# A change to a kernel

A Trainium2 kernel in Tile. Each change is traced through the code before it is run; then its result is given, and at the end why.

## The inputs

From the reference program:

~~~python
D_MODEL = 2048
BATCH = 1
SEQ = 256
DEPTH = 2
CHUNK = 64
N_MIXERS = 2
N_HEADS = 16
HEAD_DIM = D_MODEL // N_HEADS
Q_BLOCK = 128
SGU_CHUNK = 128
SGU_WIDTH = D_MODEL
SGU_GROUPS = 16
SGU_GROUP_DIM = SGU_WIDTH // SGU_GROUPS
D_FF = 4 * D_MODEL
N_FOX = (DEPTH + 1) // 2
N_SGU = DEPTH // 2
EPS = 1e-6
NEG_INF = -1e30
kernel_name = "fox_gmlp_interleaved_hybrid"
_drawn_inputs = setup_inputs
def setup_inputs(seed: int = 0) -> dict:
    key = jax.random.key(seed)
    ks = jax.random.split(key, 20)
    f32 = jnp.float32
    d_in = D_MODEL ** -0.5
    x = jax.random.normal(ks[0], (BATCH, SEQ, D_MODEL), f32)
    g_mix = 1.0 + 0.05 * jax.random.normal(ks[1], (DEPTH, D_MODEL), f32)
    g_mlp = 1.0 + 0.05 * jax.random.normal(ks[2], (DEPTH, D_MODEL), f32)
    fox_w_in = d_in * jax.random.normal(ks[3], (N_FOX, D_MODEL, 3 * D_MODEL + N_HEADS), f32)
    fox_b_f = jnp.linspace(2.0, 6.0, N_HEADS, dtype=f32)[None, :] + 0.1 * jax.random.normal(ks[4], (N_FOX, N_HEADS), f32)
    fox_g_q = 1.0 + 0.05 * jax.random.normal(ks[5], (N_FOX, HEAD_DIM), f32)
    fox_g_k = 1.0 + 0.05 * jax.random.normal(ks[6], (N_FOX, HEAD_DIM), f32)
    fox_w_out = d_in * jax.random.normal(ks[7], (N_FOX, D_MODEL, D_MODEL), f32)
    sgu_w_in = d_in * jax.random.normal(ks[8], (N_SGU, D_MODEL, 2 * SGU_WIDTH), f32)
    sgu_b_in = 0.02 * jax.random.normal(ks[9], (N_SGU, 2 * SGU_WIDTH), f32)
    sgu_g_v = 1.0 + 0.05 * jax.random.normal(ks[10], (N_SGU, SGU_GROUPS, SGU_GROUP_DIM), f32)
    sgu_w_s = 0.5 * SGU_CHUNK ** -0.5 * jax.random.normal(ks[11], (N_SGU, SGU_GROUPS, SGU_CHUNK, SGU_CHUNK), f32)
    sgu_b_s = 1.0 + 0.1 * jax.random.normal(ks[12], (N_SGU, SGU_GROUPS, SGU_CHUNK), f32)
    sgu_w_out = SGU_WIDTH ** -0.5 * jax.random.normal(ks[13], (N_SGU, SGU_WIDTH, D_MODEL), f32)
    mlp_w1 = d_in * jax.random.normal(ks[14], (DEPTH, D_MODEL, D_FF), f32)
    mlp_w2 = 0.5 * D_FF ** -0.5 * jax.random.normal(ks[15], (DEPTH, D_FF, D_MODEL), f32)
    return {"x": x, "g_mix": g_mix, "g_mlp": g_mlp,
            "fox_w_in": fox_w_in, "fox_b_f": fox_b_f, "fox_g_q": fox_g_q, "fox_g_k": fox_g_k, "fox_w_out": fox_w_out,
            "sgu_w_in": sgu_w_in, "sgu_b_in": sgu_b_in, "sgu_g_v": sgu_g_v, "sgu_w_s": sgu_w_s, "sgu_b_s": sgu_b_s, "sgu_w_out": sgu_w_out,
            "mlp_w1": mlp_w1, "mlp_w2": mlp_w2}
def setup_inputs(seed=0):
    import zlib
    import numpy as np
    out = dict(_drawn_inputs(seed))
    spreads = {}
    factors = {'fox_g_q': 3.941, 'fox_g_k': 4.481, 'sgu_b_in': 5.017, 'sgu_g_v': 6.966}
    for name, (base, spread) in spreads.items():
        noise = np.random.default_rng([zlib.crc32(name.encode()), seed]).standard_normal(out[name].shape)
        drawn = base * np.exp(spread * noise) if base else spread * noise
        out[name] = __import__('jax').numpy.asarray(drawn.astype(out[name].dtype))
    for name, factor in factors.items():
        out[name] = (out[name] * factor).astype(out[name].dtype)
    return out
~~~

## The kernel

This version passes the check below. Parts that the changes do not touch are left out, as marked.

~~~python
from contextlib import ExitStack
from itertools import chain, islice
import concourse.bass as bass
import concourse.tile as tile
from concourse import mybir
from concourse.masks import make_identity
F32 = mybir.dt.float32
F32R = mybir.dt.float32r
AF = mybir.ActivationFunctionType
ALU = mybir.AluOpType
AX = mybir.AxisListType
P = 128
D = 2048
S = 256
NT = S // P
KB = D // P
HEADS = 16
HD = D // HEADS
DFF = 4 * D
NSL = 512
GH = 4
EPS = 1e-6
NEG_INF = -1e30
C_GMIX0, C_GMLP0, C_GMIX1, C_GMLP1 = 0, 16, 32, 48
C_GQ, C_GK, C_GV, C_BU, C_BF = 64, 65, 66, 82, 98
N_PAR = 114
HALF = 1024
STAGE_BUFS = 4
SPLIT_BUFS = 4
SPLIT_AHEAD = 3
LOAD_AHEAD = SPLIT_AHEAD + STAGE_BUFS - 1
MC = 8
class Build:
# ... lines 34 to 40 stand in the diff
        self.split = {}
        self.staged = {}
    def load(self, i):
        if i >= len(self.halves) or i in self.staged or callable(self.halves[i]):
            return
        st = self.p_stage.tile([P, HALF], F32, name="w_stage")
        self.staged[i] = st
        src = self.halves[i]
        for sl in self.pieces(i):
            self.nc.sync.dma_start(out=st[:, sl], in_=src[:, sl])
    def sum_up(self, i):
        for fn in self.sums.get(i, ()):
            fn()
    def split_hi(self, i):
# ... lines 55 to 58 left out
        hi = self.p_split.tile([P, HALF], F32R, name="w_hi", bufs=SPLIT_BUFS + 1)
        self.split[i] = [hi, None]
        for sl in self.pieces(i):
            self.nc.scalar.copy(out=hi[:, sl], in_=self.staged[i][:, sl])
    def split_lo(self, i):
        if i >= len(self.halves):
            return
        st, hi = self.staged[i], self.split[i][0]
        lo = self.split[i][1] = self.p_split.tile([P, HALF], F32R, name="w_lo")
        for sl in self.pieces(i):
            self.nc.vector.tensor_tensor(out=lo[:, sl], in0=st[:, sl], in1=hi[:, sl].bitcast(F32), op=ALU.subtract)
    def pieces(self, i):
        n = 2 if i < 2 else 1
        w = HALF // n
# ... lines 73 to 103 stand in the diff
        nc = self.nc
        hi, lo = self.split[i]
        o = getattr(self, opnd)
        ws = slice((kb % 8) * P, (kb % 8 + 1) * P)
        nc.tensor.matmul(out=acc, lhsT=hi[:, ws], rhs=o[:, kb, :, :].rearrange("p a s -> p (a s)"),
                         start=(kb == 0), stop=False)
        nc.tensor.matmul(out=acc[:, 0:S], lhsT=lo[:, ws], rhs=o[:, kb, 0, :], start=False, stop=(kb == KB - 1))
    def chunk_w(self, src, opnd, done):
        i = len(self.halves)
        self.halves += [src[:, 0:HALF], src[:, HALF:]]
        acc = []
        for h in range(2):
            def work(h=h):
                if not acc:
# ... lines 118 to 131 stand in the diff
        r = self.small.tile([P, n], F32, name=name)
        nc.vector.tensor_scalar(out=v, in0=ss, scalar1=inv, scalar2=EPS, op0=ALU.mult, op1=ALU.add)
        nc.gpsimd.tensor_tensor(out=r, in0=v, in1=self.mhalf[:, 0:n], op=ALU.pow)
        return r
    def square_sum(self, ss, t, n):
        junk = self.tmp.tile([P, 2, S], F32, name="m_a").rearrange("p a s -> p (a s)")
        self.nc.scalar.activation(out=junk, in_=self.x[:, t, n * NSL:(n + 1) * NSL], func=AF.Square,
                                  accum_out=ss[:, t, n:n + 1])
    def total_rsqrt(self, ss, key):
        tot = self.small.tile([P, NT], F32, name="tot_" + key)
        self.nc.vector.tensor_reduce(out=tot, in_=ss, axis=AX.X, op=ALU.add)
        self.r[key] = self.rsqrt(tot, NT, 1.0 / D, "r_" + key)
# ... lines 144 to 146 left out
    def put_scaled(self, src, gcol, kb):
        nc = self.nc
        g = self.par[:, gcol + kb:gcol + kb + 1]
        hi, lo = self.H[:, kb, 0, :], self.H[:, kb, 1, :]
        nc.scalar.activation(out=hi, in_=src, func=AF.Copy, scale=g)
        nc.vector.scalar_tensor_tensor(out=lo, in0=src, scalar=g, in1=hi.bitcast(F32), op0=ALU.mult, op1=ALU.subtract)
# ... lines 153 to 156 left out
    def residual(self, n, acc, scale, out=False):
        nc = self.nc
        for t in range(NT):
            w = NSL // 2 if out and n == 3 else NSL
            for a in range(0, NSL, w):
                c0 = n * NSL + a
                xs, part = self.x[:, t, c0:c0 + w], acc[t][:, a:a + w]
# ... lines 164 to 168 left out
                if out:
                    nc.sync.dma_start(out=self.out[t * P:(t + 1) * P, c0:c0 + w], in_=xs)
    def next_norm(self, n, step, gcol, key):
        nc = self.nc
        if n == 0:
            self.ss[key] = self.small.tile([P, NT, 4], F32, name="ss_" + key)
        for t in range(NT):
            self.square_sum(self.ss[key], t, n)
        def transposes():
            for i in range(2):
                ps = self.aux()
# ... lines 180 to 184 left out
                for j in range(2):
                    self.put_scaled(ps[:, j * S:(j + 1) * S], gcol, 4 * n + 2 * i + j)
            if n == 3:
                self.total_rsqrt(self.ss[key], key)
        return transposes
# ... lines 190 to 198 stand in the diff
                if u == 0:
                    last[g, w] = self.unit_x(src, "H", lambda acc, step, done=done: self.at(
                        step + 3, lambda: done(acc, step + 3)))
                else:
                    last[g, w] = self.unit_x(src, "H", done)
            s = last[g, 1] + (8 if g == 0 else 5)
            self.at(last[g, 1] + 3, self.fox_mask)
            self.at(s, lambda g=g: self.fox_scores(g, 0))
            self.at(s + 1, lambda g=g: self.fox_scores(g, 1))
            self.at(s + 1, lambda g=g: self.fox_softmax(g))
            self.at(s + 5, lambda g=g: self.fox_pT(g, 0))
# ... lines 210 to 220 stand in the diff
        nc = self.nc
        ss = self.small.tile([P, NT, 4], F32, name="ss_mix0")
        for t in range(NT):
            nc.sync.dma_start(out=self.x[:, t, :], in_=self.ins["x"][:, t * D:(t + 1) * D])
# ... lines 225 to 229 left out
        self.at(8, stats)
    def fox_f(self):
        nc = self.nc
# ... lines 233 to 239 stand in the diff
            self.put_parts(wf, f[:, :, 0, :], f[:, :, 1, :])
            i = self.ident[0:2 * HEADS, :]
            nc.vector.tensor_tensor(out=sel, in0=i[:, 0:HEADS], in1=i[:, HEADS:2 * HEADS], op=ALU.add)
        def products():
            ps = self.aux()
            for kb in range(KB):
                nc.tensor.matmul(out=ps[0:2 * HEADS, :], lhsT=f[:, kb, :, :].rearrange("p a h -> p (a h)"),
                                 rhs=self.H[:, kb, :, :].rearrange("p a s -> p (a s)"),
                                 start=(kb == 0), stop=(kb == KB - 1))
            nc.scalar.copy(out=z, in_=ps[0:2 * HEADS, :])
        def by_token():
            ps = self.zf = self.aux()
            for t in range(NT):
                for a in range(2):
                    nc.tensor.matmul(out=ps[:, t * HEADS:(t + 1) * HEADS], lhsT=z[:, a * S + t * P:a * S + (t + 1) * P],
                                     rhs=sel, start=(a == 0), stop=(a == 1))
        self.at(self.now + 4, parts)
        self.at(self.now + 6, products)
        self.at(self.now + 8, by_token)
    def fox_f_gate(self):
        nc = self.nc
        n = NT * HEADS
        T = lambda name: self.small.tile([P, n], F32, name=name)
# ... lines 263 to 278 left out
    def fox_c(self):
# ... lines 280 to 286 left out
        self.c = self.small.tile([P, NT * HEADS], F32, name="c_tok")
        nc.vector.tensor_copy(out=self.c, in_=ps[:, 0:NT * HEADS])
        pt = self.aux()
        nc.tensor.matmul(out=pt[0:HEADS, 0:S], lhsT=l0, rhs=self.UO, start=True, stop=False)
        nc.tensor.matmul(out=pt[0:HEADS, P:S], lhsT=l1, rhs=U, start=False, stop=True)
        nct = self.att.tile([P, GH, P], F32, name="tt0").rearrange("p h s -> p (h s)")[0:HEADS, 0:S]
        nc.vector.tensor_scalar(out=nct, in0=pt[0:HEADS, 0:S], scalar1=-1.0, scalar2=None, op0=ALU.mult)
        nc.gpsimd.dma_start(out=self.c_dram, in_=nct)
    def fox_bias(self, g):
        nc = self.nc
        self.cb = self.att.tile([P, GH, S], F32, name="cb")
        rows = self.c_dram[g * GH:(g + 1) * GH, :].rearrange("h s -> (h s)").unsqueeze(0)
        nc.gpsimd.dma_start(out=self.cb.rearrange("p h s -> p (h s)"), in_=rows.broadcast_to([P, GH * S]))
    def fox_mask(self):
        nc, cb = self.nc, self.cb
        t0 = self.t0 = self.att.tile([P, GH, P], F32, name="tt0")
        tri = self.tri.unsqueeze(1).broadcast_to([P, GH, P])
        nc.gpsimd.tensor_tensor(out=t0, in0=cb[:, :, 0:P], in1=tri, op=ALU.add)
        nc.gpsimd.tensor_tensor(out=cb[:, :, P:S], in0=cb[:, :, P:S], in1=tri, op=ALU.add)
    def fox_qk(self, g, w, acc, step):
        nc = self.nc
# ... lines 308 to 314 stand in the diff
        nc.vector.tensor_tensor(out=sq, in0=q, in1=q, op=ALU.mult)
        ss = self.small.tile([P, NT * GH], F32, name="ss_qk")
        nc.vector.tensor_reduce(out=ss, in_=sq, axis=AX.X, op=ALU.add)
        r = self.rsqrt(ss, NT * GH, 1.0 / HD, "r_qk")
        qT = self.att.tile([P, GH, S], F32, name=nm + "T")
        setattr(self, nm + "T", qT)
        def norm():
            nc.vector.tensor_tensor(out=sq, in0=q, in1=r.unsqueeze(2).broadcast_to([P, NT * GH, HD]), op=ALU.mult)
        def transposes():
            for hp in range(2):
                ps = self.aux()
                for j in range(2):
                    for t in range(NT):
                        nc.tensor.transpose(out=ps[:, j * S + t * P:j * S + (t + 1) * P],
                                            in_=sq[:, t * GH + 2 * hp + j, :], identity=self.ident)
# ... lines 330 to 344 left out
    def fox_scores(self, g, hp):
        nc = self.nc
        if hp == 0:
            self.s = self.att.tile([P, GH, S + P], F32, name="scores")
        p0, p1 = self.aux(), self.aux()
# ... lines 350 to 363 left out
    def fox_softmax(self, g):
# ... lines 365 to 374 left out
        def norm():
            nc.vector.reciprocal(out=rden, in_=den)
            for t, sl in enumerate(parts):
                w = sl.stop - sl.start
                nc.vector.tensor_tensor(out=s[:, :, sl], in0=s[:, :, sl],
                                        in1=rden[:, t, :].unsqueeze(2).broadcast_to([P, GH, w]), op=ALU.mult)
        self.at(self.now + 2, norm)
    def fox_pT(self, g, hp):
        nc = self.nc
        if hp == 0:
            self.pT = self.att.tile([P, GH, S + P], F32, name="probsT")
        for h in (2 * hp, 2 * hp + 1):
            ps = self.aux()
# ... lines 388 to 391 left out
    def fox_av(self, g, hp):
        nc = self.nc
        ps = self.aux()
        for j in range(2):
            h = 2 * hp + j
            nc.tensor.matmul(out=ps[:, j * S:(j + 1) * S], lhsT=self.v[:, 0, h * HD:(h + 1) * HD],
                             rhs=self.pT[:, h, 0:S], start=True, stop=False)
            nc.tensor.matmul(out=ps[:, j * S + P:(j + 1) * S], lhsT=self.v[:, 1, h * HD:(h + 1) * HD],
                             rhs=self.pT[:, h, S:S + P], start=False, stop=True)
# ... lines 401 to 413 stand in the diff
        acc = []
        index = {}
        def run(parts, new):
            for c, h in new:
                index[c, h] = len(self.halves)
                self.halves.append(srcs[c][:, h * HALF:(h + 1) * HALF])
            def work():
                if not acc:
                    if late:
                        acc.extend(self.acc()[:, 0:S] for _ in range(2))
                    else:
                        bank = self.acc()
                        acc.extend((bank[:, 0:S], bank[:, S:2 * S], bank))
                for c, a, b in parts:
                    for kb in range(a, b):
                        hi, lo = self.split[index[c, kb // 8]]
                        ws = slice((kb % 8) * P, (kb % 8 + 1) * P)
                        xh, xl = self.H[:, kb, 0, :], self.H[:, kb, 1, :]
# ... lines 432 to 438 stand in the diff
            run([(0, 8, 12), (1, 0, 4)], [(0, 1)])
            yield
            run([(1, 4, 12)], [(1, 0)])
            yield
            run([(0, 12, 16), (1, 12, 16)], [(1, 1)])
        else:
            for c in range(2):
                for h in range(2):
# ... lines 447 to 453 stand in the diff
        rb2 = self.rb.unsqueeze(1).broadcast_to([P, 2, S])
        def done(acc):
            a = self.tmp.tile([P, 2, S], F32, name="m_a")
            if len(acc) == 3:
                nc.vector.scalar_tensor_tensor(out=a, in0=acc[2].rearrange("p (b s) -> p b s", s=S), scalar=0.0, in1=rb2,
                                               op0=ALU.max, op1=ALU.mult)
            else:
                for j in range(2):
                    nc.vector.scalar_tensor_tensor(out=a[:, j, :], in0=acc[j], scalar=0.0, in1=self.rb,
                                                   op0=ALU.max, op1=ALU.mult)
            nc.scalar.activation(out=a, in_=a, func=AF.Square)
            o = self.A[:, 8 * (c % 2):8 * (c % 2) + 8, :, :].rearrange("p (q k) a s -> p q k a s", q=2)[:, :, p, :, :]
            nc.scalar.copy(out=o[:, :, 0, :], in_=a)
            self.at(self.now + 1, lambda: self.quarters(c, p, a, o))
        return done
# ... lines 469 to 481 stand in the diff
    def token_r(self, key):
        nc = self.nc
        r = self.r[key]
        dg = self.tmp.tile([P, 2, S], F32, name="m_a")[:, 0, :]
        for t in range(NT):
            nc.vector.tensor_scalar(out=dg[:, t * P:(t + 1) * P], in0=self.ident, scalar1=r[:, t:t + 1], scalar2=None,
                                    op0=ALU.mult)
# ... lines 489 to 515 stand in the diff
                ("p6", "Q", 1, "b22", summed(1), ((1, n0, ALU.add),)),
                ("p7", "R", 0, "b11", summed(2), ((1, n1, ALU.subtract),)),
                ("p5", "Q", 2, "b12", summed(0), ((0, n1, ALU.subtract), (1, n1, ALU.subtract))),
# ... lines 519 to 567 stand in the diff
            acc = []
            for q in range(2):
                for h in range(2):
                    i = len(self.halves)
                    self.halves.append(self.w2_quad(l, c, n, q)[:, h * HALF:(h + 1) * HALF])
                    def work(i=i, q=q, h=h, acc=acc, n=n):
                        if not acc:
                            acc.extend(self.acc() for _ in range(NT))
                        hi, lo = self.split[i]
                        order = [(k, t) for k in range(2) for t in range(NT)]
                        for k, t in order:
                            b = 8 * (c % 2) + 4 * q + 2 * h + k
                            xh, xl = (self.A[:, b, a, t * P:(t + 1) * P] for a in range(2))
                            ws = slice(k * NSL, (k + 1) * NSL)
# ... lines 582 to 593 stand in the diff
                    yield
    def first(self, l, c):
        for p in range(4):
            b = (l * MC + c) * 8 + p
            yield from self.pair_w3([self.ins["w1"][b], self.ins["w1"][b + 4]], self.relu2(c, p), late=c == p == 0)
    @staticmethod
    def merge(a, na, b, nb):
        i = j = 0
        while i < na or j < nb:
            if j >= nb or (i < na and i * nb <= j * na):
                next(a)
                i += 1
            else:
                next(b)
                j += 1
# ... lines 609 to 616 stand in the diff
            self.SC = self.sp.tile([P, 2, 4, 4, 2, P], F32R, name="SC")
        self.at(s0, begin)
        self.at(s0 + 3, lambda: self.token_r(key))
        def ended(n, step):
            self.at(step + 2, self.next_norm(n, step, gcol, nkey))
        for _ in self.first(l, 0):
# ... lines 623 to 640 stand in the diff
                        lambda acc, step, n=n: self.sgu_v(n, acc, step))
        self.at(s0 + 14, lambda: self.token_r("mix1"))
        for kb in range(16):
            self.chunk_w(ins["sgu_u"][kb], "H", lambda acc, step, kb=kb: self.sgu_u(kb, acc, step))
        self.out_proj("sgu_out", C_GMLP1, "mlp1")
    def sgu_load(self):
        nc = self.nc
        self.end_mix()
        self.sg = self.mix()
        self.wsT = self.sg.tile([P, 16, P], F32, name="wsT")
        nc.sync.dma_start(out=self.wsT, in_=self.ins["sgu_ws"])
        self.mixT = self.sg.tile([P, 16, S], F32, name="mixT")
        self.at(self.now + 5, lambda: nc.vector.tensor_tensor(
            out=self.wsT, in0=self.wsT, in1=self.UO[:, 0:P].unsqueeze(1).broadcast_to([P, 16, P]), op=ALU.mult))
    def sgu_v(self, n, acc, step):
        nc = self.nc
        r = self.r["mix1"]
        bv = self.sg.tile([P, NSL], F32, name="bv")
        bs = self.sg.tile([P, 4, P], F32, name="bs")
        nc.scalar.dma_start(out=bv, in_=self.ins["sgu_bv"][n])
        nc.scalar.dma_start(out=bs, in_=self.ins["sgu_bs"][n])
        v = self.sg.tile([P, NT, 4, HD], F32, name="v_sg")
        sq = self.sg.tile([P, NT, 4, HD], F32, name="v_sq")
# ... lines 664 to 677 left out
        def mix():
            for gp in range(2):
                ps = self.aux()
                for j in range(2):
                    g = 2 * gp + j
                    for t in range(NT):
                        nc.tensor.matmul(out=ps[:, j * S + t * P:j * S + (t + 1) * P], lhsT=sq[:, t, g, :],
                                         rhs=self.wsT[:, 4 * n + g, :], start=True, stop=True)
                for j in range(2):
                    g = 2 * gp + j
                    gv = self.par[:, C_GV + 4 * n + g:C_GV + 4 * n + g + 1]
                    nc.vector.scalar_tensor_tensor(
                        out=self.mixT[:, 4 * n + g, :].rearrange("p (t s) -> p t s", t=NT),
                        in0=ps[:, j * S:(j + 1) * S].rearrange("p (t s) -> p t s", t=NT), scalar=gv,
                        in1=bs[:, g, :].unsqueeze(1).broadcast_to([P, NT, P]), op0=ALU.mult, op1=ALU.add)
# ... lines 693 to 695 left out
    def sgu_u(self, kb, acc, step):
        nc = self.nc
        part = self.tmp.tile([P, 2, S], F32, name="m_a")[:, 0, :]
        a = self.sg.tile([P, S], F32, name="u_a", bufs=3)
        nc.scalar.copy(out=part, in_=acc[:, S:2 * S])
        nc.vector.tensor_tensor(out=a, in0=acc[:, 0:S], in1=part, op=ALU.add)
        nc.vector.tensor_tensor(out=a, in0=a, in1=self.rb, op=ALU.mult)
        def gelu():
            nc.scalar.activation(out=a, in_=a, func=AF.Gelu_apprx_tanh, bias=self.par[:, C_BU + kb:C_BU + kb + 1])
        def gate():
            nc.vector.tensor_tensor(out=a, in0=a, in1=self.mixT[:, kb, :], op=ALU.mult)
        def parts():
            self.put_parts(a, self.A[:, kb, 0, :], self.A[:, kb, 1, :])
        self.at(step + 1, gelu)
        self.at(step + 2, gate)
        self.at(step + 3, parts)
    def run(self):
        tc, nc, ins = self.tc, self.nc, self.ins
        with ExitStack() as ctx:
            pool = lambda name, bufs, **kw: ctx.enter_context(tc.tile_pool(name=name, bufs=bufs, **kw))
            const = pool("const", 1)
            self.p_stage = pool("stage", STAGE_BUFS)
            self.p_split = pool("split", SPLIT_BUFS)
            self.small = pool("small", 1)
# ... lines 720 to 731 stand in the diff
            self.par = const.tile([P, N_PAR], F32, name="par")
            self.c_dram = dram.tile([HEADS, S], F32, name="c_dram")
            self.ident = const.tile([P, P], F32, name="ident")
            self.tri = const.tile([P, P], F32, name="tri")
            self.UO = const.tile([P, 2 * P], F32, name="UO")
            self.mhalf = const.tile([P, 8], F32, name="mhalf")
# ... lines 738 to 744 stand in the diff
            staged = [i for i, src in enumerate(self.halves) if not callable(src)]
            self.loads = {}
            for m, i in enumerate(staged):
                if m >= LOAD_AHEAD:
                    self.loads.setdefault(staged[m - STAGE_BUFS] - SPLIT_AHEAD + 1, []).append(i)
            with tc.manual_schedule():
                nc.scalar.dma_start(out=self.par, in_=ins["par"])
                nc.vector.memset(self.UO, 1.0)
                nc.vector.memset(self.mhalf, -0.5)
                xT = self.xT = self.p_a.tile([P, 2 * KB * S], F32, name="A")
                for i in range(KB // 2):
                    sl = slice(2 * i * S, 2 * (i + 1) * S)
                    nc.sync.dma_start(out=xT[:, sl], in_=ins["xT"][:, sl])
                    if i < STAGE_BUFS:
                        self.load(i)
                nc.scalar.copy(out=self.gq, in_=self.mhalf[:, 0:1])
                warm = self.aux()
# ... lines 762 to 769 left out
                for i in range(STAGE_BUFS, LOAD_AHEAD):
                    self.load(i)
                for i in range(SPLIT_AHEAD):
                    self.h_init(i)
                    self.split_hi(i)
                    self.split_lo(i)
# ... lines 776 to 784 stand in the diff
                        self.load(j)
                    if i + SPLIT_AHEAD < KB // 2:
                        self.h_init(i + SPLIT_AHEAD)
# ... lines 788 to 798 stand in the diff
    return v.reshape(n * 4, P, 4 * NSL)
def _w_chunks(w):
    n = w.shape[1] // P
    return w.reshape(KB, P, n, P).transpose(2, 1, 0, 3).reshape(n, P, KB * P)
def _lay_out(i):
    import numpy as np
    cols = lambda a: np.reshape(a, (-1, P)).T
    wi = i["fox_w_in"][0]
    qkv = wi[:, :3 * D].reshape(D, 3, 4, NSL).transpose(0, 2, 1, 3).reshape(D, 3 * D)
    sw, sb = i["sgu_w_in"][0], i["sgu_b_in"][0]
    par = [cols(i["g_mix"][0]), cols(i["g_mlp"][0]), cols(i["g_mix"][1]), cols(i["g_mlp"][1]),
           cols(i["fox_g_q"][0]), cols(i["fox_g_k"][0]), cols(i["sgu_g_v"][0]), cols(sb[:D]),
           np.broadcast_to(i["fox_b_f"][0], (P, HEADS))]
    x = i["x"][0]
    a = {
        "x": x.reshape(NT, P, D).transpose(1, 0, 2).reshape(P, NT * D),
        "xT": x.T.reshape(KB, P, S).transpose(1, 0, 2).reshape(P, KB * S),
        "par": np.concatenate(par, axis=1),
        "fox_in": _x_chunks(qkv),
        "fox_f": wi[:, 3 * D:].reshape(KB, P, HEADS).transpose(1, 0, 2).reshape(P, KB * HEADS),
        "fox_out": _x_chunks(i["fox_w_out"][0]),
# ... lines 820 to 829 left out
def kernel(**inputs):
# ... lines 831 to 835 left out
    arrays, ins = {}, {}
    for name, a in laid.items():
        arrays[f"in_{name}"] = a
        ins[name] = nc.dram_tensor(f"in_{name}", a.shape, mybir.dt.from_np(a.dtype), kind="ExternalInput").ap()
# ... lines 840 to 844 left out
~~~

## The check

Each version is built for the chip and then run in the instruction-level simulator with its race detector on. The run must end, and the outputs must be finite and agree with the reference within bounds. A version can fail by a data race, a semaphore race, a deadlock, NaN or inf, wrong values, a read of memory that it has not written, or a refusal by the build. The simulator fills memory that was never written with NaN and refuses most reads of bytes that still belong to an earlier tile. Tile gives a tile its slot at its first write; tiles of one tag take their slots in the order in which the code first writes them, while other ready work may be reordered; a deadlock over slots is found when the kernel is built. The race detector takes semaphore waits and drains, with what follows from them, as order. Queue order serves between TensorE's matmuls and transposes, except in the row-tile case below; on another engine it does not order a compute instruction's write after an earlier compute instruction's read, whatever the distance. It also counts as data races, when nothing orders them, two engines on one PSUM bank and 32-partition quadrant, reads included; two matmuls from different row tiles of one tiling mode into one bank and quadrant; and two Pool instructions in which different Q7 cores both read or both write the same 16 partitions, the cores being counted from each operand's start partition. A wait on an engine's compute instruction covers its earlier compute instructions. Most reads of SBUF or PSUM bytes last written under another tensor's name are refused, padding included.

## Change 1, to the kernel above

~~~diff
--- before.py
+++ after.py
@@ -34,7 +34,10 @@
     def __init__(self, tc, ins, out):
         self.tc, self.nc, self.ins, self.out = tc, tc.nc, ins, out
         self.halves = []
-        self.steps = []
+        self.seq = []
+        self.steps = 0
+        self.side = None
+        self.behind = {}
         self.sums = {}
         self.quads = {}
         self.tasks = {}
@@ -73,31 +76,46 @@
         return [slice(j * w, (j + 1) * w) for j in range(n)]
     def at(self, step, fn):
         self.tasks.setdefault(step, []).append(fn)
-    def unit_x(self, chunks, opnd, done, by_token=False):
+    def add(self, work, main=True):
+        self.seq.append((main, work))
+        if main:
+            self.steps += 1
+            if self.side:
+                self.side()
+    def beside(self, steps, start, count, end):
+        given = [0]
+        def side():
+            want = count * (self.steps - start) // (end - start)
+            while given[0] < min(want, count):
+                given[0] += 1
+                next(steps)
+        self.side = side
+    def no_side(self, steps):
+        self.side = None
+        assert next(steps, None) is None
+    def unit_x(self, chunks, opnd, done, k_first=0):
         nc = self.nc
         acc = []
         for c, src in enumerate(chunks):
             for h in range(2):
                 i = len(self.halves)
                 self.halves.append(src[:, h * HALF:(h + 1) * HALF])
-                def work(i=i, k0=c * 4 + h * 2):
+                def work(i=i, k0=k_first + c * 4 + h * 2):
                     if not acc:
                         acc.extend(self.acc() for _ in range(NT))
                     hi, lo = self.split[i]
                     o = getattr(self, opnd)
                     order = [(k, t) for k in range(2) for t in range(NT)]
-                    if by_token and k0 == KB - 2:
-                        order.sort(key=lambda kt: kt[1])
                     for k, t in order:
                         kb = k0 + k
                         ws = slice(k * NSL, (k + 1) * NSL)
                         xh = o[:, kb, 0, t * P:(t + 1) * P]
                         xl = o[:, kb, 1, t * P:(t + 1) * P]
-                        nc.tensor.matmul(out=acc[t], lhsT=xh, rhs=hi[:, ws], start=(kb == 0), stop=False)
+                        nc.tensor.matmul(out=acc[t], lhsT=xh, rhs=hi[:, ws], start=(kb == k_first), stop=False)
                         nc.tensor.matmul(out=acc[t], lhsT=xh, rhs=lo[:, ws], start=False, stop=False)
                         nc.tensor.matmul(out=acc[t], lhsT=xl, rhs=hi[:, ws], start=False, stop=(kb == KB - 1))
-                self.steps.append(work)
-        last = len(self.steps) - 1
+                self.add(work)
+        last = self.steps - 1
         self.at(last, lambda: done(acc, last))
         return last
     def mm_w(self, i, acc, kb, opnd):
@@ -118,14 +136,16 @@
                     acc.append(self.acc())
                 for kb in range(8 * h, 8 * h + 8):
                     self.mm_w(i + h, acc[0], kb, opnd)
-            self.steps.append(work)
-        last = len(self.steps) - 1
+            self.add(work)
+        last = self.steps - 1
         self.at(last, lambda: done(acc[0], last))
         return last
     def acc(self):
         return self.p_acc.tile([P, NSL], F32, name="acc")
     def aux(self):
         return self.p_aux.tile([P, NSL], F32, name="aux")
+    def sum_bank(self, name):
+        return self.p_sum.tile([P, NSL], F32, name=name)
     def rsqrt(self, ss, n, inv, name):
         nc = self.nc
         v = self.small.tile([P, n], F32, name=name + "_v")
@@ -190,9 +210,14 @@
     def fox(self):
         nc, ins = self.nc, self.ins
         last = {}
+        side = self.fox_out_first()
         for g in range(4):
             for w in range(3):
                 u = g * 3 + w
+                if u == 7:
+                    for p in range(4):
+                        self.at(self.steps - 3 + p, lambda p=p: self.fox_sums(p))
+                    self.beside(side, self.steps, 28, 12 * KB // 2 - 4)
                 src = [ins["fox_in"][u * 4 + c] for c in range(4)]
                 done = (lambda acc, step, g=g, w=w: self.fox_qk(g, w, acc, step)) if w < 2 else (
                     lambda acc, step, g=g: self.fox_v(g, acc, step))
@@ -210,11 +235,31 @@
             self.at(s + 6, lambda g=g: self.fox_pT(g, 1))
             self.at(s + 7, lambda g=g: self.fox_av(g, 0))
             self.at(s + 8, lambda g=g: self.fox_av(g, 1))
+        self.no_side(side)
         self.at(2, self.x_norm)
         self.at(9, self.alloc_a)
         self.at(3, self.fox_f)
         self.at(12, self.fox_f_gate)
         self.at(14, self.fox_c)
+    def fox_sums(self, p):
+        if p == 0:
+            self.SC = self.att.tile([P, 4, 4, 2, P], F32R, name="SC")
+        o = self.A[:, p:p + 5:4, :, :]
+        a = self.tmp.tile([P, 2, S], F32, name="m_a")
+        self.nc.vector.tensor_tensor(out=a, in0=o[:, :, 0, :].bitcast(F32), in1=o[:, :, 1, :].bitcast(F32), op=ALU.add)
+        s = self.tmp.tile([P, 2, S], F32, name="m_a").rearrange("p a (t s) -> p (a t) s", t=NT)
+        self.quarter_sums(a, s, self.SC[:, p, :, :, :])
+    def fox_out_first(self):
+        free = {}
+        w = self.ins["fox_out"]
+        for n in range(4):
+            def src(b, n=n):
+                q, h = int(b[1]) - 1, int(b[2]) - 1
+                return w[n * 4 + q].rearrange("p (k c) -> p k c", k=4)[:, :, h * S:(h + 1) * S]
+            yield from self.sum_unit(src, lambda q, t: (lambda k: tuple(
+                self.A[:, 4 * q + k, a, t * P:(t + 1) * P] for a in range(2))), lambda m: (lambda k: tuple(
+                    self.SC[:, k, m, a, :] for a in range(2))), (n * NSL, n * NSL + S), S, free,
+                lambda name: self.sum_bank("Q" if name == "Q" else "R"), main=False)
     def alloc_a(self):
         self.A = self.p_a.tile([P, KB, 2, S], F32R, name="A")
     def x_norm(self):
@@ -233,7 +278,7 @@
         wf = self.att.tile([P, GH, S + P], F32, name="scores").rearrange("p h s -> p (h s)")
         wf = wf[:, 0:KB * HEADS].rearrange("p (k h) -> p k h", h=HEADS)
         nc.sync.dma_start(out=wf, in_=self.ins["fox_f"].rearrange("p (k h) -> p k h", h=HEADS))
-        f = self.att.tile([P, KB, 2, HEADS], F32R, name="f_parts")
+        f = self.att.tile([P, KB, 2, HEADS], F32R, name="tt0")
         sel = self.small.tile([2 * HEADS, HEADS], F32, name="sel")
         z = self.att.tile([P, GH, S + P], F32, name="probsT").rearrange("p h s -> p (h s)")[0:2 * HEADS, 0:2 * S]
         def parts():
@@ -308,7 +353,8 @@
         r0 = self.r["mix0"]
         nm = "qk"[w]
         q = self.att.tile([P, NT * GH, HD], F32, name="qk_nat")
-        sq = self.att.tile([P, NT * GH, HD], F32, name="qk_sq")
+        sq = self.att.tile([P, GH, S + P], F32, name="scores").rearrange("p h s -> p (h s)")
+        sq = sq[:, 0:NT * GH * HD].rearrange("p (n d) -> p n d", d=HD)
         for t in range(NT):
             nc.scalar.activation(out=q[:, t * GH:(t + 1) * GH, :].rearrange("p h d -> p (h d)"), in_=acc[t],
                                  func=AF.Copy, scale=r0[:, t:t + 1])
@@ -401,13 +447,13 @@
         kb = g * GH + 2 * hp
         src = ps.rearrange("p (h s) -> p h s", s=S)
         self.put_parts(src, self.A[:, kb:kb + 2, 0, :], self.A[:, kb:kb + 2, 1, :])
-    def out_proj(self, name, gcol, key):
+    def out_proj(self, name, gcol, key, first=0):
         for n in range(4):
             def done(acc, step, n=n):
                 self.residual(n, acc, None)
                 tr = self.next_norm(n, step, gcol, key)
                 self.at(step + (2 if n < 3 else 1), tr)
-            self.unit_x([self.ins[name][n * 4 + c] for c in range(4)], "A", done)
+            self.unit_x([self.ins[name][n * 4 + c] for c in range(first, 4)], "A", done, first * 4)
     def pair_w3(self, srcs, done, late=False):
         nc = self.nc
         i = len(self.halves)
@@ -432,7 +478,7 @@
                         nc.tensor.matmul(out=acc[c], lhsT=hi[:, ws], rhs=xh, start=(kb == 0), stop=False)
                         nc.tensor.matmul(out=acc[c], lhsT=hi[:, ws], rhs=xl, start=False, stop=False)
                         nc.tensor.matmul(out=acc[c], lhsT=lo[:, ws], rhs=xh, start=False, stop=(kb == KB - 1))
-            self.steps.append(work)
+            self.add(work)
         if late:
             run([(0, 0, 8)], [(0, 0)])
             yield
@@ -447,7 +493,7 @@
                     run([(c, 8 * h, 8 * h + 8)], [(c, h)])
                     if (c, h) != (1, 1):
                         yield
-        self.at(len(self.steps) - 1, lambda: done(acc))
+        self.at(self.steps - 1, lambda: done(acc))
         yield
     def relu2(self, c, p):
         nc = self.nc
@@ -469,13 +515,14 @@
     def quarters(self, c, p, a, o):
         nc = self.nc
         nc.vector.tensor_tensor(out=o[:, :, 1, :], in0=a, in1=o[:, :, 0, :].bitcast(F32), op=ALU.subtract)
-        s = self.sp.tile([P, 4, P], F32, name="sums")
+        self.quarter_sums(a, self.sp.tile([P, 4, P], F32, name="sums"), self.SC[:, c % 2, p, :, :, :])
+    def quarter_sums(self, a, s, d):
+        nc = self.nc
         a11, a21, a12, a22 = a[:, 0, 0:P], a[:, 0, P:S], a[:, 1, 0:P], a[:, 1, P:S]
         nc.vector.tensor_tensor(out=s[:, 0], in0=a22, in1=a21, op=ALU.subtract)
         nc.vector.scalar_tensor_tensor(out=s[:, 1], in0=s[:, 0], scalar=-1.0, in1=a11, op0=ALU.mult, op1=ALU.subtract)
         nc.vector.tensor_tensor(out=s[:, 2], in0=a11, in1=a21, op=ALU.subtract)
         nc.vector.tensor_tensor(out=s[:, 3], in0=a12, in1=s[:, 1], op=ALU.add)
-        d = self.SC[:, c % 2, p, :, :, :]
         nc.scalar.copy(out=d[:, :, 0, :], in_=s)
         self.at(self.now + 1, lambda: nc.vector.tensor_tensor(out=d[:, :, 1, :], in0=s, in1=d[:, :, 0, :].bitcast(F32),
                                                               op=ALU.subtract))
@@ -489,27 +536,28 @@
         ps = self.aux()
         nc.tensor.matmul(out=ps[:, 0:S], lhsT=self.UO[:, P:2 * P], rhs=dg, start=True, stop=True)
         nc.scalar.copy(out=self.rb, in_=ps[:, 0:S])
-    def add_x(self, t, n, bank, op=ALU.add, out=False):
-        for a in range(0, NSL, NSL // 2 if out == 2 else NSL):
-            w = NSL // 2 if out == 2 else NSL
-            xs = self.x[:, t, n * NSL + a:n * NSL + a + w]
+    def add_x(self, t, col, width, bank, op=ALU.add, out=0):
+        w = width // max(out, 1)
+        for a in range(0, width, w):
+            xs = self.x[:, t, col + a:col + a + w]
             self.nc.vector.tensor_tensor(out=xs, in0=xs, in1=bank[:, a:a + w], op=op)
             if out:
-                self.nc.sync.dma_start(out=self.out[t * P:(t + 1) * P, n * NSL + a:n * NSL + a + w], in_=xs)
+                self.nc.sync.dma_start(out=self.out[t * P:(t + 1) * P, col + a:col + a + w], in_=xs)
     def w2_quad(self, l, c, n, q):
         return self.ins["w2"][((l * MC + c) // 2 * 4 + n) * 4 + c % 2 * 2 + q]
-    def sum_unit(self, l, c, u, out):
-        nc = self.nc
-        n0, n1 = 2 * u, 2 * u + 1
+    def mlp_unit(self, l, c, u, out):
+        return self.sum_unit(
+            lambda b: self.w2_quad(l, c, 2 * u + int(b[2]) - 1, int(b[1]) - 1),
+            lambda q, t: (lambda k: tuple(self.A[:, 8 * (c % 2) + 4 * q + k, a, t * P:(t + 1) * P] for a in range(2))),
+            lambda m: (lambda k: tuple(self.SC[:, c % 2, k, m, a, :] for a in range(2))),
+            (2 * u * NSL, (2 * u + 1) * NSL), NSL, self.free,
+            lambda name: self.sum_bank(name) if name in "QR" else self.acc(), out=out)
+    def sum_unit(self, src, blk, summed, cols, width, free, new_bank, out=False, main=True):
+        nc = self.nc
+        n0, n1 = cols
         bank, quad = {}, {}
         first, last = {}, {}
-        def blk(q, t):
-            def get(k):
-                b = 8 * (c % 2) + 4 * q + k
-                return self.A[:, b, 0, t * P:(t + 1) * P], self.A[:, b, 1, t * P:(t + 1) * P]
-            return get
-        def summed(n):
-            return lambda k: (self.SC[:, c % 2, k, n, 0, :], self.SC[:, c % 2, k, n, 1, :])
+        nk = HALF // width
         plan = (("p1", "Q", 0, "b11", blk(0, 0), ((0, n0, ALU.add),)),
                 ("p3", "C12", 0, "b22", summed(3), ((0, n1, ALU.add),)),
                 ("p2", "C11", 0, "b21", blk(1, 0), ((0, n0, ALU.add),)),
@@ -519,49 +567,52 @@
                 ("p4", "R", 1, "b21", blk(1, 1), ((1, n0, ALU.add),)))
         ends = {(0, n0, "C11"): 1, (0, n1, "Q"): 1, (1, n0, "R"): 2, (1, n1, "Q"): 1}
         for name, bname, before, b, x, adds in plan:
-            for j in range(2):
+            for j in range(4 // nk):
                 i = len(self.halves)
                 self.halves.append(lambda b=b, j=j: quad[b][:, j * HALF:(j + 1) * HALF])
                 def work(i=i, j=j, bname=bname, before=before, x=x):
                     if bname not in bank:
-                        bank[bname] = self.aux() if bname in "QR" else self.acc()
+                        bank[bname] = new_bank(bname)[:, 0:width]
                     hi, lo = self.split[i]
-                    for k in range(2):
-                        xh, xl = x(2 * j + k)
-                        ws = slice(k * NSL, (k + 1) * NSL)
+                    for k in range(nk * j, nk * j + nk):
+                        xh, xl = x(k)
+                        ws = slice((k - nk * j) * width, (k - nk * j + 1) * width)
                         for m, (s, w) in enumerate(((xh, hi), (xh, lo), (xl, hi))):
-                            nc.tensor.matmul(out=bank[bname], lhsT=s, rhs=w[:, ws], start=(before == j == k == m == 0),
-                                             stop=(j == k == 1 and m == 2), skip_group_check=True)
-                self.steps.append(work)
-                step = len(self.steps) - 1
+                            nc.tensor.matmul(out=bank[bname], lhsT=s, rhs=w[:, ws], start=(before == k == m == 0),
+                                             stop=(k == 3 and m == 2), skip_group_check=True)
+                step = len(self.seq)
                 first.setdefault(name, step)
                 last[name] = step
-                if j == 1:
+                if j == 4 // nk - 1:
                     for t, n, op in adds:
-                        self.at(step + 1, lambda t=t, n=n, op=op, bname=bname: self.add_x(
-                            t, n, bank[bname], op, out and ends.get((t, n, bname), 0)))
+                        self.behind.setdefault(step + 1, []).append(lambda t=t, n=n, op=op, bname=bname: self.add_x(
+                            t, n, width, bank[bname], op, out and ends.get((t, n, bname), 0)))
+                self.add(work, main)
                 yield
-        def load(b, n, q):
-            t = quad[b] = self.sp.tile([P, 2 * HALF], F32, name=b)
-            nc.sync.dma_start(out=t, in_=self.w2_quad(l, c, n, q))
+        def tile_of(b):
+            return quad[b].rearrange("p (k c) -> p k c", k=4) if len(src(b).shape) == 3 else quad[b]
+        def load(b):
+            quad[b] = self.sp.tile([P, 4 * width], F32, name=b)
+            nc.sync.dma_start(out=tile_of(b), in_=src(b))
         ahead = dict(b11=9, b22=9, b21=9, b12=13)
-        for b, n, q, use, free in (("b11", n0, 0, "p1", "p7"), ("b22", n1, 1, "p3", "p6"), ("b21", n0, 1, "p2", "p4"),
-                                   ("b12", n1, 0, "p2", "p5")):
-            step = max(first[use] - SPLIT_AHEAD - ahead[b], self.free.get(b, 0), 0)
-            self.quads.setdefault(step, []).append(lambda b=b, n=n, q=q: load(b, n, q))
-            self.free[b] = last[free] - SPLIT_AHEAD + 1
+        for b, use, end in (("b11", "p1", "p7"), ("b22", "p3", "p6"), ("b21", "p2", "p4"), ("b12", "p2", "p5")):
+            step = max(first[use] - SPLIT_AHEAD - ahead[b], free.get(b, 0), 0)
+            self.quads.setdefault(step, []).append(lambda b=b: load(b))
+            free[b] = last[end] - SPLIT_AHEAD + 1
             if b == "b12":
                 self.quads.setdefault(step + 3, []).append(lambda: nc.gpsimd.dma_start(
-                    out=quad["b12"], in_=self.w2_quad(l, c, n0, 0), accum_op=ALU.add))
+                    out=tile_of("b12"), in_=src("b11"), accum_op=ALU.add))
         def sums(o, x, y, op):
             return lambda: nc.vector.tensor_tensor(out=quad[o], in0=quad[x], in1=quad[y], op=op)
         def dma_sum(o, x):
             return lambda: nc.gpsimd.dma_start(out=quad[o], in_=quad[x], accum_op=ALU.add)
-        t2 = first["p6"] - 1
+        t2 = max(first["p6"] - 1, last["p3"] + 1)
+        t4 = max(t2 + 2, last["p2"] + 1)
+        t3 = max(t2, first["p7"] - 1)
+        assert t2 <= first["p6"] and t3 <= first["p7"] and t4 < first["p4"]
         self.sums.setdefault(t2, []).append(sums("b22", "b22", "b12", ALU.add))
-        self.sums.setdefault(first["p7"] - 1, []).append(sums("b11", "b22", "b11", ALU.subtract))
-        self.sums.setdefault(t2 + 2, []).append(dma_sum("b21", "b22"))
-        assert t2 > last["p3"] and t2 + 1 > last["p2"] and first["p7"] - 1 > last["p1"]
+        self.sums.setdefault(t3, []).append(sums("b11", "b22", "b11", ALU.subtract))
+        self.sums.setdefault(t4, []).append(dma_sum("b21", "b22"))
     def plain_unit(self, l, c, u, out, ended):
         nc = self.nc
         for n in (2 * u, 2 * u + 1):
@@ -582,12 +633,12 @@
                             for m, (s, w) in enumerate(((xh, hi), (xh, lo), (xl, hi))):
                                 nc.tensor.matmul(out=acc[t], lhsT=s, rhs=w[:, ws], start=(q == h == k == m == 0),
                                                  stop=(q == h == k == 1 and m == 2))
-                    self.steps.append(work)
+                    self.add(work)
                     if (q, h) == (1, 1):
-                        step = len(self.steps) - 1
+                        step = self.steps - 1
                         def done(acc=acc, n=n, step=step):
                             for t in range(NT):
-                                self.add_x(t, n, acc[t], out=out)
+                                self.add_x(t, n * NSL, NSL, acc[t], out=int(out))
                             if ended:
                                 ended(n, step)
                         self.at(step, done)
@@ -609,8 +660,8 @@
         for g in (a, b):
             assert next(g, None) is None
     def mlp(self, l, key, gcol, nkey):
-        s0 = len(self.steps)
-        self.free = dict.fromkeys(("b11", "b12", "b21", "b22"), s0 + 1)
+        s0 = self.steps
+        self.free = dict.fromkeys(("b11", "b12", "b21", "b22"), len(self.seq) + 1)
         def begin():
             self.end_mix()
             self.sp = self.mix()
@@ -623,18 +674,18 @@
             pass
         for c in range(MC):
             if c < MC - 1:
-                second = chain(self.sum_unit(l, c, 0, False), self.sum_unit(l, c, 1, False))
+                second = chain(self.mlp_unit(l, c, 0, False), self.mlp_unit(l, c, 1, False))
                 self.merge(self.first(l, c + 1), 16, second, 28)
                 continue
             out = nkey is None
-            self.merge(self.plain_unit(l, c, 0, out, None if out else ended), 8, self.sum_unit(l, c, 1, out), 14)
+            self.merge(self.plain_unit(l, c, 0, out, None if out else ended), 8, self.mlp_unit(l, c, 1, out), 14)
             if not out:
-                e = len(self.steps) - 1
+                e = self.steps - 1
                 for n in range(2, 4):
                     self.at(e - 1 + n, lambda n=n, e=e: self.at(e + 1 + n, self.next_norm(n, 0, gcol, nkey)))
     def sgu(self):
         nc, ins = self.nc, self.ins
-        s0 = len(self.steps)
+        s0 = self.steps
         self.at(s0 + 1, self.sgu_load)
         for n in range(4):
             self.unit_x([ins["sgu_v"][n * 4 + c] for c in range(4)], "H",
@@ -720,12 +771,13 @@
             self.tmp = pool("tmp", 2)
             dram = pool("dram", 1, space=bass.MemoryType.DRAM)
             self.p_acc = pool("acc", 4, space=bass.MemoryType.PSUM)
-            self.p_aux = pool("aux", 4, space=bass.MemoryType.PSUM)
+            self.p_aux = pool("aux", 2, space=bass.MemoryType.PSUM)
+            self.p_sum = pool("sum", 1, space=bass.MemoryType.PSUM)
             self.p_a = pool("a", 1)
             mix = ctx.enter_context(ExitStack())
             self.mix = lambda: mix.enter_context(tc.tile_pool(name="mix", bufs=1))
             self.end_mix = mix.close
-            self.att = self.mix()
+            self.att = self.sp = self.mix()
             self.ss, self.r = {}, {}
             self.H = const.tile([P, KB, 2, S], F32R, name="H")
             self.x = const.tile([P, NT, D], F32, name="x_res")
@@ -738,7 +790,7 @@
             self.gq = const.tile([P, 1], F32, name="gq")
             self.rb = const.tile([P, S], F32, name="rb")
             self.fox()
-            self.out_proj("fox_out", C_GMLP0, "mlp0")
+            self.out_proj("fox_out", C_GMLP0, "mlp0", 2)
             self.mlp(0, "mlp0", C_GMIX1, "mix1")
             self.sgu()
             self.mlp(1, "mlp1", None, None)
@@ -776,9 +828,10 @@
                 nc.vector.tensor_scalar(out=self.gq, in0=self.par[:, C_GQ:C_GQ + 1], scalar1=float(HD) ** -0.5,
                                         scalar2=None, op0=ALU.mult)
                 self.split_hi(SPLIT_AHEAD)
-                i = 0
-                while i < len(self.steps) or any(s >= i for s in self.tasks):
-                    self.now = i
+                now = -1
+                for i, (main, work) in enumerate(self.seq):
+                    now += main
+                    self.now = now
                     for fn in self.quads.get(i, ()):
                         fn()
                     for j in self.loads.get(i, ()):
@@ -788,11 +841,16 @@
                     self.split_lo(i + SPLIT_AHEAD)
                     self.sum_up(i + SPLIT_AHEAD + 1)
                     self.split_hi(i + SPLIT_AHEAD + 1)
-                    if i < len(self.steps):
-                        self.steps[i]()
-                    for fn in self.tasks.get(i, ()):
+                    work()
+                    for fn in chain(self.behind.get(i, ()), self.tasks.get(now, ()) if main else ()):
                         fn()
-                    i += 1
+                for fn in self.behind.get(len(self.seq), ()):
+                    fn()
+                while any(s > now for s in self.tasks):
+                    now += 1
+                    self.now = now
+                    for fn in self.tasks.get(now, ()):
+                        fn()
 def _x_chunks(w):
     n = w.shape[1] // NSL
     v = w.reshape(4, 4, P, n, NSL).transpose(3, 0, 2, 1, 4)
~~~

### Trace

1. Hunks in order.
- `__init__`: `seq`, `steps` as a count, `side`, `behind`.
- `add`/`beside`/`no_side`, and `unit_x` with `k_first`: main and side work share `seq`.
- `chunk_w` uses `add`; `sum_bank` takes pool `sum`.
- `fox`: `fox_sums` tasks and side units over heads 0 to 7.
- `fox_sums`, `fox_out_first`: tags `SC`, `m_a`, `b11`..`b22`, `Q`, `R`.
- `f` moves to tag `tt0`, `sq` to tag `scores`.
- `out_proj` starts at chunk `first`.
- `quarter_sums` is factored out; `add_x` takes a column and a width.
- `sum_unit` is generalised; `mlp` keys `free` by `len(self.seq)`.
- PSUM: `aux` 4 to 2, new `sum`.
- The run loop walks `seq`.

2. Does `halves[i]` still pair with `seq[i]`? `unit_x` appends a half, then `self.add(work)` appends the work and only afterwards calls `side()`. The side generator appends one half and then one work. `chunk_w` adds two halves at once, but `no_side` has cleared `side` by then. The pairing is one to one.

3. How many side works are there? With width 256, `nk = 1024 // 256 = 4`, so `range(4 // nk)` is one work per product: 7 for each n, 28 in all. Unit u=7 starts at step 56; `end` is 92, so `want = 28*(steps-56)//36`. At 57 it is 0, at 58 it is 1, at 92 it is 28. The count rises by at most one per main step, so two side works are never adjacent. `no_side` resumes the generator once more, which registers the n=3 loads, and then finds it empty.

4. Side positions for n=0: p1 58, p3 60, p2 62, p6 65, p7 67, p5 69, p4 71; for n=1: 74, 76, 78, 81, 83, 85, 87. Are A blocks 0 to 7 ready? Group 1 has `last[1,1]` = 39 and s = 44; `fox_av` runs at 51 and 52. `fox_sums(p)` runs at 53 to 56, after both. `A[:, p:p+5:4]` gives blocks p and p+4, so for p=3 blocks 3 and 7. The last low part of `SC` is issued at 57, and p3 reads `SC` at 60.

5. Quads for n=0: b11 load at 58-3-9 = 46, b12 at 46 with its accumulate at 49, b22 at 48, b21 at 50. t2 = max(64, 61) = 64, t3 = 66, t4 = max(66, 63) = 66; every assert holds. `sum_up(64)` runs at i=60, after p3's `split_lo` at 57 and before `split_hi(65)` at 61. `sum_up(66)` runs at i=62, before `split_hi(67)`. For n=1, b11 is reloaded at max(62, 65) = 65, after p7's `split_lo` at 64; b22 at 64, after p6's at 62; b12 at 67, after p5's at 66; b21 at 69, after p4's at 68. No overwrite precedes a read.

6. Is the algebra valid for unmodified `fox_out` weights? The sums become b12' = b11+b12, b22' = b11+b12+b22, b11' = b12+b22, b21' = b21+b22'. For token half 1 and n0, Q after p6 plus R gives a11·0 + a21·b11 + a22·b21. For half 0 and n1, p3 minus Q gives a12·b22 + a11·b12. For half 1 and n1, minus p7 minus Q gives a21·b12 + a22·b22. All are correct. `_x_chunks` orders each chunk as (k, column), so `"p (k c) -> p k c"` with `h * S` selects the right half. `out_proj` with `first=2` sums kb 8 to 15 and starts at `kb == k_first`. No block is missed or counted twice.

7. PSUM: acc 4 + aux 2 + Q and R = 8 banks. In the fox units C12, C11 and R are successive tiles of tag `R`. C12 is read in `behind[61]`, and C11 is first written at 62. C11 is read in `behind[63]`, and R is first written at 67. R's p4 is read in `behind[72]`, and the next C12 comes at 76. Q is read at `behind[70]` and reopened at 74. Starts occur only where `before == k == m == 0`, on a new tile, and there is one group per bank. This meets the Trainium skill's PSUM rule that an accumulation group's first matmul clears the written bits.

8. Are two `aux` slots enough? `fox_scores` takes two per call and `fox_c` takes two. `zf` holds one from step 11 to the gate. The evacuations in `fox_scores` are left out; the visible users read their banks in the same call. No printed line holds three.

9. Reused tags. `wf` is read by `parts` at 7 and `sq` is first written at 10. Group g reads `scores` to 24g+26 (29 for g=0); the next q writes at 24g+31. `f` is read at 9 and `nct` is written at 14. `sq` needs 1024 words and `scores` has 1536. Each reuse follows the last read.

10. Space: the printed att tags now come to 34 KiB + `SC` 16 KiB + quads 16 KiB = 66 KiB. The mlp phase of the passing kernel uses 32 + 32 + 2 = 66 KiB in the same place. The printed peak does not rise.

11. Tag `m_a` has two slots. `fox_sums(0)` at 53 writes a0 and s0; the low part, which reads s0, is queued for 54. `tasks[54]` already holds `fox_sums(1)` from the build, so s1's first write is coded before s0's last read. Is that a cycle? a1 takes a0's slot, whose readers were all issued at 53. s1 needs s0's release, which needs the low subtraction. That subtraction needs only s0 and the ScalarE copy `nc.scalar.copy(out=d[:, :, 0, :], in_=s)`, both already issued, and no later `m_a` tile. The dependency graph has no cycle: the subtraction is ready work that may go ahead. It would become a deadlock only if `tc.manual_schedule()` fixed strict code order on VectorE, which no printed line shows. The same pattern recurs at 55 and 56.

12. The loop: `quads`, `loads`, `sums` and `behind` use seq indices; `tasks` use main steps. `mlp` sets `self.free` to `len(self.seq) + 1`, one past the position where `begin` sets `self.sp`. `behind[len(seq)]` and the later tasks are drained at the end. `add_x` with `out` 0, 1 or 2 gives w = width, width, width/2, as before. `x` columns are updated on VectorE only, after the step-8 statistics.

13. Weighing: arithmetic, indices, banks and reload times hold. The riskiest new access is s1's write in tag `m_a`, which is closed only by the low subtraction depending on nothing later (`in0=s, in1=d[:, :, 0, :]`). If the builder keeps strict order there, a slot deadlock comes first. The forecast is a pass, with that deadlock as the main alternative.

Verdict before the run: it passes the check (chance of passing: 60 in 100).

### Result

The version deadlocked.

~~~text
DeadlockException: Deadlock detected!
Tile m_a_1563 (needed by I-1564, InstTensorTensor from kernel.py::522) is waiting for a slot of tag 'm_a' (without tag= or offset=, a tile's tag is its name) of pool 'tmp' (bufs=2); all of that tag's slots are held by m_a_1537, m_a_1561.
Tile w_stage_1637 (needed by I-1638, InstDMACopy from kernel.py::53) is waiting for a slot of tag 'w_stage' (without tag= or offset=, a tile's tag is its name) of pool 'stage' (bufs=4); all of that tag's slots are held by w_stage_1491, w_stage_1516, w_stage_1543, w_stage_1570.
If the tiles on a line above must be live at the same time, raise bufs= for their tag or give some of them another tag.
  line 899, in kernel: with tile.TileContext(nc) as tc:
~~~

## Trying a fix

Step 11 holds the fault: `m_a_1537` is s0, `m_a_1561` is a1, and `m_a_1563` is s1, first written by I-1564. `w_stage_1637` likely follows, VectorE's splits standing behind I-1564. Each `fox_sums` must be queued behind the preceding low subtraction.

~~~diff
--- before.py
+++ after.py
@@ -216,6 +216,5 @@
                 u = g * 3 + w
                 if u == 7:
-                    for p in range(4):
-                        self.at(self.steps - 3 + p, lambda p=p: self.fox_sums(p))
+                    self.at(self.steps - 3, lambda: self.fox_sums(0))
                     self.beside(side, self.steps, 28, 12 * KB // 2 - 4)
                 src = [ins["fox_in"][u * 4 + c] for c in range(4)]
@@ -250,4 +249,6 @@
         s = self.tmp.tile([P, 2, S], F32, name="m_a").rearrange("p a (t s) -> p (a t) s", t=NT)
         self.quarter_sums(a, s, self.SC[:, p, :, :, :])
+        if p < 3:
+            self.at(self.now + 1, lambda: self.fox_sums(p + 1))
     def fox_out_first(self):
         free = {}
~~~

`quarter_sums` queues the low subtraction before `fox_sums` queues its successor, so s0's last read is coded before s1's first write at steps 54, 55 and 56. The four calls keep steps 53 to 56, and the last low part keeps 57, before p3 at 60. No tile or byte is added. The risk is a second fault in later units, such as the reloads or the two `aux` banks; groups 0 and 1 had already been scheduled past their scores, so a pass is favoured. Chance of passing: 82 in 100.

The patched version read memory that it had not written, or went out of bounds.

~~~text
RuntimeError: Attempt to read data for sbuf tensor A_408 (id: 75) accessed memory that's uninitialized
~~~

### A second try, on top of the first

The first deadlock is gone; this read shows a fault it hid. `A_408` is likely the tile of `alloc_a`. `out_proj` begins at step 96. With `first=2` its n=0 unit reads kb 8 to 11 at 96 and 97, kb 12 and 13 at 98, kb 14 and 15 at 99. Group 3 has `last[3,1]` = 87 and s = 92, so `fox_av` writes kb 12 and 13 at 99 and 14 and 15 at 100, and a step's work precedes its tasks. Before the change those reads came at 102 and 103. The argument `2` set this off. A repair must move the reads to 100 and 101 at the earliest. Running chunk 2 of n=0 and n=1 before either chunk 3 does this without squeezing the attention steps, whose code is partly left out.

~~~diff
--- before.py
+++ after.py
@@ -94,12 +94,12 @@
         self.side = None
         assert next(steps, None) is None
-    def unit_x(self, chunks, opnd, done, k_first=0):
-        nc = self.nc
-        acc = []
+    def unit_x(self, chunks, opnd, done, k_first=0, k_at=0, acc=None):
+        nc = self.nc
+        acc = [] if acc is None else acc
         for c, src in enumerate(chunks):
             for h in range(2):
                 i = len(self.halves)
                 self.halves.append(src[:, h * HALF:(h + 1) * HALF])
-                def work(i=i, k0=k_first + c * 4 + h * 2):
+                def work(i=i, k0=k_at + c * 4 + h * 2):
                     if not acc:
                         acc.extend(self.acc() for _ in range(NT))
@@ -117,5 +117,6 @@
                 self.add(work)
         last = self.steps - 1
-        self.at(last, lambda: done(acc, last))
+        if done:
+            self.at(last, lambda: done(acc, last))
         return last
     def mm_w(self, i, acc, kb, opnd):
@@ -450,4 +451,11 @@
         self.put_parts(src, self.A[:, kb:kb + 2, 0, :], self.A[:, kb:kb + 2, 1, :])
     def out_proj(self, name, gcol, key, first=0):
+        accs = [[] for _ in range(4)]
+        def part(n, a, done):
+            b = 4 if done else a + 1
+            self.unit_x([self.ins[name][n * 4 + c] for c in range(a, b)], "A", done, first * 4, a * 4, accs[n])
+        if first:
+            for n in range(2):
+                part(n, first, None)
         for n in range(4):
             def done(acc, step, n=n):
@@ -455,5 +463,5 @@
                 tr = self.next_norm(n, step, gcol, key)
                 self.at(step + (2 if n < 3 else 1), tr)
-            self.unit_x([self.ins[name][n * 4 + c] for c in range(first, 4)], "A", done, first * 4)
+            part(n, first + 1 if first and n < 2 else first, done)
     def pair_w3(self, srcs, done, late=False):
         nc = self.nc
~~~

Chunk 2 of n=0 and n=1 takes steps 96 to 99, chunk 3 of n=0 takes 100 and 101, and chunk 3 of n=1 takes 102 and 103, so each block of `A` is written one step before its first read. Starts stay at kb 8 and stops at kb 15. The new risk is that n=1 takes its two `acc` banks at 98, when n=0 holds two; the last v unit ends at 95 and likely frees its pair there. Units n=2 and n=3 keep their steps, so a pass is favoured. Chance of passing: 83 in 100.

The patched version passed the check.

The run confirms both patches together; the patched version was not run on a chip. The faults are cured and the change stays whole, but n=0 and n=1 hold all four `acc` banks from 98. That the v unit's pair was free rested on left-out lines. "each block of `A` is written one step before its first read" is true of kb 12 to 15; kb 8 to 11 are written at 75 and 76. "must move the reads": earlier writes would also serve. "must be queued behind the preceding low subtraction" is too strict as well: a tag of its own for `s` in pool `tmp` (bufs=2) would also break this wait over slots, if SBUF has the room.

## Why change 1 failed

Two rules decide the case. From the code and the first message: with two slots, s0's last reader must be written before s1's first write. The build found no way round, so under `tc.manual_schedule()` the later subtraction did not move ahead.

From the run loop, which calls `work()` before the step's tasks: a block of `A` that a task writes at one step can be read by a main work from the next step on.

In the passing kernel `s` had its own tag `sums`, and calls from `relu2` lay at least four works apart. There `out_proj` also began at kb 0, which put six steps between step 96 and its first read of kb 12.

On a chip. The build stops while the instructions are being ordered, so no program exists and nothing reaches a chip.

The trace in hindsight. Step 11 went wrong. It had the order exactly: "s1's first write is coded before s0's last read". It then closed the matter with "the subtraction is ready work that may go ahead", taking the check's general remark that other ready work may be reordered to hold inside `with tc.manual_schedule():`, where the message shows that it did not help. A run loop that places every split, sum and task by hand was the warning that code order would stand. Step 13 rested the riskiest access on the same dependency argument, though it rightly named this deadlock as the main alternative.

The second fault was missed too. Step 6 checked that `first=2` covers kb 8 to 15, but not when those blocks are written. Step 4 made that comparison for blocks 0 to 7 only. Carried on to group 3, whose `fox_av` runs at 99 and 100, it would have met reads at 98 and 99. Step 13's "indices, banks and reload times hold" left this question out.

Step 4's dates for `fox_sums` and `SC` hold, and the patched version keeps them.

To carry over. When a change lets a tile's last read be deferred to a later step inside `tc.manual_schedule()`, and later calls draw on the same tag's slots, list each step's tasks in append order. Where the two are on the same engine, the deferred read must be written before the next call's first write that needs its slot. When a change drops the first part of a loop, the remaining reads come earlier: date each one again against the write that feeds it.
